# A change to a kernel

A Trainium2 kernel in raw Bass. Each change is traced through the code before it is run; then its result is given, and at the end why.

## The inputs

From the reference program:

~~~python
D_MODEL = 1024
BATCH = 1
SEQ = 1024
DEPTH = 1
CHUNK = 64
Q_BLOCK = 128
D_MIX = D_MODEL
GLA_WIDTH = D_MIX // 2
GLA_HEADS = 4
GLA_DV = GLA_WIDTH // GLA_HEADS
GLA_DK = GLA_DV // 2
GLA_LOWRANK = 16
GLA_TAU = 16.0
DIFF_WIDTH = D_MIX - GLA_WIDTH
DIFF_HEADS = 4
DIFF_DV = DIFF_WIDTH // DIFF_HEADS
DIFF_DQK = DIFF_DV // 2
ROPE_DIM = DIFF_DQK // 4
ROPE_THETA = 500000.0
MEM_LEN = 256
CROSS_HEADS = 4
CROSS_DH = D_MODEL // CROSS_HEADS
EPS = 1e-6
GLA_QK = GLA_HEADS * GLA_DK
DIFF_QK = DIFF_HEADS * 2 * DIFF_DQK
IN_SPLITS = (GLA_QK, GLA_QK, GLA_WIDTH, GLA_WIDTH, GLA_LOWRANK,
             DIFF_QK, DIFF_QK, DIFF_WIDTH, DIFF_WIDTH)
D_IN = 2 * GLA_QK + 2 * GLA_WIDTH + GLA_LOWRANK + 2 * DIFF_QK + 2 * DIFF_WIDTH
kernel_name = "hybrid_gla_diffattn_parallel_heads"
_drawn_inputs = setup_inputs
def setup_inputs(seed: int = 0) -> dict:
    key = jax.random.key(seed)
    ks = jax.random.split(key, 24)
    f32 = jnp.float32
    nrm = lambda k, shape, scale: jax.random.normal(k, shape, f32) * scale
    x = jax.random.normal(ks[0], (BATCH, SEQ, D_MODEL), f32)
    mem = jax.random.normal(ks[1], (BATCH, MEM_LEN, D_MODEL), f32)
    start = jax.random.randint(ks[2], (BATCH, 1), 0, 1024, dtype=jnp.int32)
    positions = (start + jnp.arange(SEQ, dtype=jnp.int32)[None, :]).astype(jnp.int32)
    return {
        "x": x,
        "mem": mem,
        "positions": positions,
        "norm_mix_w": 1.0 + nrm(ks[3], (DEPTH, D_MODEL), 0.02),
        "w_in": nrm(ks[4], (DEPTH, D_MODEL, D_IN), D_MODEL ** -0.5),
        "w_alpha2": nrm(ks[5], (DEPTH, GLA_LOWRANK, GLA_QK), GLA_LOWRANK ** -0.5),
        "b_alpha2": nrm(ks[6], (DEPTH, GLA_QK), 0.1),
        "gla_norm_w": 1.0 + nrm(ks[7], (DEPTH, GLA_DV), 0.02),
        "lam_q1": nrm(ks[8], (DEPTH, DIFF_DQK), 0.1),
        "lam_k1": nrm(ks[9], (DEPTH, DIFF_DQK), 0.1),
        "lam_q2": nrm(ks[10], (DEPTH, DIFF_DQK), 0.1),
        "lam_k2": nrm(ks[11], (DEPTH, DIFF_DQK), 0.1),
        "diff_norm_w": 1.0 + nrm(ks[12], (DEPTH, DIFF_DV), 0.02),
        "w_out": nrm(ks[13], (DEPTH, D_MIX, D_MODEL), D_MIX ** -0.5),
        "norm_cross_w": 1.0 + nrm(ks[14], (DEPTH, D_MODEL), 0.02),
        "norm_mem_w": 1.0 + nrm(ks[15], (DEPTH, D_MODEL), 0.02),
        "w_cq": nrm(ks[16], (DEPTH, D_MODEL, D_MODEL), D_MODEL ** -0.5),
        "w_ckv": nrm(ks[17], (DEPTH, D_MODEL, 2 * D_MODEL), D_MODEL ** -0.5),
        "w_co": nrm(ks[18], (DEPTH, D_MODEL, D_MODEL), D_MODEL ** -0.5),
        "final_norm_w": 1.0 + nrm(ks[19], (D_MODEL,), 0.02),
    }
def setup_inputs(seed=0):
    import zlib
    import numpy as np
    out = dict(_drawn_inputs(seed))
    spreads = {}
    factors = {'norm_mix_w': 3.011,
     'b_alpha2': 3.294,
     'gla_norm_w': 7.163,
     'lam_k1': 8.0,
     'lam_q2': 8.0,
     'diff_norm_w': 8.0,
     'norm_cross_w': 8.0,
     'norm_mem_w': 8.0,
     'final_norm_w': 2.838}
    for name, (base, spread) in spreads.items():
        noise = np.random.default_rng([zlib.crc32(name.encode()), seed]).standard_normal(out[name].shape)
        drawn = base * np.exp(spread * noise) if base else spread * noise
        out[name] = __import__('jax').numpy.asarray(drawn.astype(out[name].dtype))
    for name, factor in factors.items():
        out[name] = (out[name] * factor).astype(out[name].dtype)
    return out
~~~

## The kernel

This version passes the check below. Parts that the changes do not touch are left out, as marked.

~~~python
import math
from contextlib import ExitStack
import numpy as np
from concourse import mybir
F32 = mybir.dt.float32
F32R = mybir.dt.float32r
BF16 = mybir.dt.bfloat16
I32 = mybir.dt.int32
U32 = mybir.dt.uint32
ALU = mybir.AluOpType
ACT = mybir.ActivationFunctionType
AX = mybir.AxisListType
P = 128
S, D, M = 1024, 1024, 256
TT, KT, MT = S // P, D // P, M // P
EPS = 1e-6
CH = 64
GH, GDK, GDV, RANK = 4, 64, 128, 16
DH_N, DQK, DV = 4, 64, 128
XH, XD = 4, 256
ROPE, THETA = 16, 500000.0
LAM_INIT = 0.8 - 0.6 * math.exp(0.0)
NPAIR = GH // 2
NCH = S // CH
GLA_STEPS, DIFF_STEPS = NPAIR * TT, DH_N * TT
NEG = -1e30
C_GQ, C_GK, C_GV, C_GG, C_GA, C_DQ = 0, 256, 512, 1024, 1536, 1552
WC = 512
NW = 13
NRAW = 4
NSTAGE = 4
NV = 11
GROUPS = [("gqk",)] + [("gla", p) for p in range(NPAIR)] + [("diff", h) for h in range(DH_N)]
GROUPS += [("ck", 0), ("ck", 1), ("cv", 0), ("cv", 1), ("out", 0), ("out", 1)]
GROUPS += [("cq", 0), ("cq", 1), ("cq", 0), ("co", 0), ("co", 1), ("cq", 1), ("co", 0), ("co", 1)]
def group_stages():
    use = [[("G0", n, k) for n in range(2) for k in range(KT)]]
    use += [[("proj", p * TT + t) for t in range(TT)] for p in range(NPAIR)]
    use += [[("proj", GLA_STEPS + h * TT + t) for t in range(TT)] for h in range(DH_N)]
    use += [[("K", 4 * g + c) for c in range(4)] for g in range(2)]
    use += [[("V", g, m) for m in range(MT)] for g in range(2)]
    use += [[("X", g, t) for t in range(TT)] for g in range(2)]
    asked = [[[("Q", half, 2 * g + c // 2, c % 2) for c in range(4)] for g in range(2)] for half in range(2)]
    mapped = [[[("C", half, g, t) for t in range(TT // 2)] for g in range(2)] for half in range(2)]
    return use + [*asked[0], asked[1][0], *mapped[0], asked[1][1], *mapped[1]]
def stages():
    def tr(t):
        return [("tr", t, 0), ("tr", t, 1)]
    plan = [("zeros",), ("sq", 0), ("scale", 0), ("vec",), ("sq", 1), ("scale", 1), *tr(0), ("w", 0), ("sq", 2), ("scale", 2)]
    plan += [*tr(1), ("w", 1), ("sq", 3), ("scale", 3), *tr(2), ("const",), ("w", 2), *tr(3), ("w", 3), ("ga", 0)]
    plan += [("w", 4), ("sq", 4), ("scale", 4), ("G0", 0, 0), ("z", 0), ("sq", 5), ("scale", 5), ("w", 5), ("gate", 0)]
    plan += [("G0", 0, 1), *tr(4), ("w", 6), ("G0", 0, 2), *tr(5), ("gsum", 0), ("sq", 6), ("scale", 6), ("G0", 0, 3)]
    plan += [("w", 7), ("gexp", 0), ("sq", 7), ("scale", 7), ("G0", 0, 4), *tr(6), ("gdec", 0), ("G0", 0, 5), *tr(7), ("ang",)]
    plan += [("w", 8), ("G0", 0, 6), ("w", 9), ("G0", 0, 7), ("w", 10)] + [("G0e", 0, c) for c in range(4)]
    plan += [("ga", 1), ("sq", TT), ("scale", TT), ("w", 11), ("sin",), ("G0", 1, 0), ("z", 1), ("w", 12), ("gate", 1), ("G0", 1, 1)]
    plan += [("sq", TT + 1), ("scale", TT + 1), ("rope",), ("G0", 1, 2), *tr(TT), ("w", 13), ("gsum", 1), ("G0", 1, 3), ("w", 14)]
    plan += [("G0", 1, 4), *tr(TT + 1), ("gexp", 1), ("w", 15), ("gdec", 1), ("G0", 1, 5), ("G0", 1, 6)]
    plan += [("G0", 1, 7)] + [("G0e", 1, c) for c in range(4)]
    plan.append(("glaprep",))
    plan.extend([("proj", 0), ("qk", 0), ("kdT", 0)])
    for s in range(GLA_STEPS):
        if s:
            plan.append(("ovar", s - 1))
        plan.extend([("sc", s), ("kv", s)])
        if s + 1 < GLA_STEPS:
            plan.extend([("qk", s + 1), ("kdT", s + 1)])
        if s:
            plan.append(("ofin", s - 1))
        plan.extend([("proj", s + 1), ("o", s)])
    plan.extend([("ovar", GLA_STEPS - 1), ("proj", GLA_STEPS + 1), ("ofin", GLA_STEPS - 1), ("TQK", 0)])
    def turned_maps(i):
        return [("T", i, g) for g in range(i % TT // 4 + 1)]
    last = DIFF_STEPS - 1
    head3 = DIFF_STEPS - TT
    reloads = {head3 - 5: [("loadm", 0, 0), ("loadm", 1, 0)]}
    for t in range(TT):
        reloads[head3 - 3 + t] = [("MT", t, 0)] + ([("loadm", t + 2, 0)] if t < TT - 2 else [("loadm", t - 6, 1)])
    for t in range(4):
        reloads.setdefault(head3 + 3 + t, []).extend([("MT", t, 1), ("loadm", t + 2, 1)])
    plan.extend([("S", 0), ("E", 0), ("comb", 0), ("TQK", 1), ("proj", GLA_STEPS + 2)])
    for i in range(last):
        plan.append(("S", i + 1))
        plan.extend([("pvvar", i - 1)] if i else [])
        plan.extend(turned_maps(i))
        if i + 2 < DIFF_STEPS:
            plan.append(("TQK", i + 2))
        plan.extend([("pvfin", i - 1)] if i else [])
        plan.extend([("E", i + 1), ("comb", i + 1)])
        if i + 3 < DIFF_STEPS:
            plan.append(("proj", GLA_STEPS + i + 3))
        if i >= last - 2:
            plan.append(("K", i - last + 2))
        plan.append(("PV", i))
        if i >= last - 2:
            plan.append(("Ke", i - last + 2))
        plan.extend(reloads.get(i, []))
    plan.extend([("K", 2), *turned_maps(last), ("pvvar", last - 1), ("pvfin", last - 1), ("Ke", 2), ("K", 3), ("PV", last)])
    plan.extend([("Ke", 3), ("MT", 4, 1), ("loadm", 6, 1), ("pvvar", last), ("pvfin", last), ("K", 4), ("Ke", 4)])
    plan.extend([("MT", 5, 1), ("loadm", 7, 1)])
    plan.extend(("loadx", t) for t in range(2))
    plan.extend([("K", 5), ("Ke", 5), ("K", 6), ("Ke", 6), ("MT", 6, 1), ("K", 7), ("Ke", 7)])
    plan.extend([("V", 0, 0), ("MT", 7, 1), ("V", 0, 1), ("V", 1, 0), ("V", 1, 1)])
    plan.extend(("loadx", t) for t in range(2, TT))
    plan.append(("loadw",))
    for t in range(TT):
        plan.append(("X", 0, t))
    for t in range(TT):
        plan.extend([("X", 1, t), ("nsq", t)])
        if 1 <= t <= 4:
            plan.extend(("HT", t - 1, kk) for kk in range(2))
    def query(u, d):
        return ("Q", u // XH, u % XH, d)
    def split(u, d):
        return ("Qe", u // XH, u % XH, d)
    def head(kind, u):
        return (kind, u // XH, u % XH)
    def turned(u):
        return [(*head("PT", u), m) for m in range(MT)]
    def mixed_values(u):
        return [(*head("O", u), d) for d in range(2)]
    def attend(u):
        plan.extend([query(u + 1, 0), head("SC", u)] + (turned(u - 1) if u % XH else []))
        plan.extend([split(u + 1, 0), head("soft", u), query(u + 1, 1), split(u + 1, 1)])
        plan.extend(mixed_values(u - 1) if u % XH else [])
# ... lines 125 to 127 left out
    last = XH - 1
# ... lines 129 to 138 left out
    last = 2 * XH - 1
# ... lines 140 to 145 left out
def with_weights(plan):
    use = group_stages()
    place = {stage: n for n, stage in enumerate(plan)}
    def behind(stage):
        n = place[stage]
        if stage[0] == "proj" and stage[1] > GLA_STEPS:
            while plan[n][0] != "E":
                n += 1
        elif stage[0] == "proj":
            ends = ("o",)
            while n + 1 < len(plan) and not (plan[n][0] in ends and plan[n + 1][0] not in ends):
                n += 1
        elif stage[0] == "Q":
            n = place[("Qe", *stage[1:])]
        return plan[n]
    after = {}
    for g in range(2, len(use)):
        before = use[g - 1]
        early = NW - KT
        for k in range(KT):
            where = before[(k + 1) * len(before) // (early + 1)] if k < early and len(before) > 4 else (
                before[min(k // 2, len(before) - 2)] if k < early else before[-1])
            if k >= early and where[0] == "proj" and where[1] > GLA_STEPS:
                i = where[1] - GLA_STEPS - 3
                where = ("PV", i) if k == early else ("T", i + 1, (i + 1) % TT // 4)
                after.setdefault(where, []).append(("w", g * KT + k))
                continue
            after.setdefault(behind(where), []).append(("w", g * KT + k))
    out = []
    for stage in plan:
        out.append(stage)
        out.extend(sorted(after.get(stage, [])))
    order = [stage[1] for stage in out if stage[0] == "w"]
    assert order == sorted(order)
    return out
PLAN = with_weights(stages())
SEEN = {}
NTH = {}
for _stage in PLAN:
    SEEN[_stage[0]] = SEEN.get(_stage[0], 0) + 1
    NTH[_stage] = SEEN[_stage[0]]
def at(kind, *which):
    return NTH[(kind, *which)]
def rings(kinds):
    out = {}
    for stage in PLAN:
        if stage[0] in kinds:
            out[stage] = len(out)
    return out
TQK_BANK = [1, 7] + [7 if i % TT < 4 else 1 for i in range(DIFF_STEPS - 2)]
TR = rings({"T", "MT", "HT", "PT"})
RELOADS = [stage for stage in PLAN if stage[0] == "MT"]
RELOAD = {stage: n for n, stage in enumerate(RELOADS)}
PJ = rings({"K", "V", "X", "Q", "O", "C"})
PJ_BANKS = (0, 2, 3, 1)
GROUP_OF = {stage: g for g, use in enumerate(group_stages()) for stage in use}
FIRST_USE = {use[0] for use in group_stages()} | {("Ca", 1, 0, 0)}
LAST_USE = {use[-1] for use in group_stages()}
SPLIT = rings({"Ke", "V", "Qe", "O"})
def late_banks():
    bank = {stage: PJ_BANKS[n % 4] for stage, n in PJ.items()}
    for c, b in enumerate((0, 0, 0, 2, 3, 0, 2, 3)):
        bank[("K", c)] = b
    a, b, c, d = (PJ_BANKS[(PJ[("Q", 1, XH - 1, 0)] + n) % 4] for n in range(4))
    bank[("C", 1, 0, 0)], bank[("C", 1, 0, 1)], bank[("C", 1, 0, 2)] = a, 4, 5
    for h in (XH - 2, XH - 1):
        bank[("O", 1, h, 0)], bank[("O", 1, h, 1)] = ((b, c), (d, b))[h - XH + 2]
    later = [("C", 1, 0, 3)] + [("C", 1, 1, t) for t in range(4)]
    for stage, n in zip(later, (c, d, b, a, 4)):
        bank[stage] = n
    before, held = {}, {}
    for stage in PLAN:
        if stage[0] == "Ca":
            stage = ("C", *stage[1:])
        if stage in PJ and stage not in before:
            before[stage] = held.get(bank[stage])
            held[bank[stage]] = stage
    return bank, before
LATE_BANK, LATE_BEFORE = late_banks()
def own_signals(kinds):
    count, out = 0, {}
    for stage in PLAN:
        if stage[0] in kinds:
            count += stage not in LAST_USE
            out[stage] = count
    return out
PROJ_DONE = own_signals({"proj"})
LATE_DONE = own_signals({"K", "V", "X", "Q", "O", "C"})
def new_states(s):
    n = 2 * (s % TT) + 1
    return [n, n + 1] if n + 1 < NCH else [n]
def state_no(s, n):
    return s // TT * (NCH - 1) + n
def wait(eng, sem, value):
    if value > 0:
        eng.wait_ge(sem, value)
def build(nc, a, out):
    with ExitStack() as ctx:
        def sb(name, shape, dt=F32, stack=ctx):
            return stack.enter_context(nc.sbuf_tensor(name, shape, dt))
        def sem(name):
            return ctx.enter_context(nc.semaphore(name))
        bank0 = ctx.enter_context(nc.psum_tensor("bank0", [P, 512], F32))
        bank1 = ctx.enter_context(nc.psum_tensor("bank1", [P, 512], F32))
        wide = ctx.enter_context(nc.psum_tensor("banks2to5", [P, 4, 512], F32))
        last2 = ctx.enter_context(nc.psum_tensor("banks6to7", [P, 2, 512], F32))
        banks = [bank0[:, :], bank1[:, :]] + [wide[:, j, :] for j in range(4)] + [last2[:, j, :] for j in range(2)]
        actT_hi = sb("actT_hi", [P, KT, S], F32R)
        actT_lo = sb("actT_lo", [P, KT, S], F32R)
        w_hi = sb("w_hi", [P, NW, WC], F32R)
        w_lo = sb("w_lo", [P, NW, WC], F32R)
# ... lines 257 to 362 left out
        mixed = nc.dram_tensor("mixed", (S, D), F32, kind="Internal").ap()
# ... lines 364 to 391 left out
        pj_pe, pj_act, pj_dve = sem("proj_pe"), sem("proj_act"), sem("proj_dve")
# ... lines 393 to 397 left out
        ring_pe, ring_act, ring_dve = sem("turned_pe"), sem("turned_hi"), sem("turned_lo")
        tq_pe, tq_act, tq_dve = sem("diff_qkT_pe"), sem("diff_qkT_hi"), sem("diff_qkT_lo")
# ... lines 400 to 408 left out
        def weight_tile(n):
            kind, *which = GROUPS[n // KT]
            k = n % KT
            if kind == "gqk":
                return w_in[k, :, 0:WC], nw_mix[:, k:k + 1]
            if kind == "gla":
                both = w_in[k, :, C_GV:C_GA].rearrange("p (j c) -> p j c", j=2)
                return both[:, :, 256 * which[0]:256 * which[0] + 256], nw_mix[:, k:k + 1]
            if kind == "diff":
                four = w_in[k, :, C_DQ:C_DQ + 2048].rearrange("p (j c) -> p j c", j=4)
                return four[:, :, P * which[0]:P * which[0] + P], nw_mix[:, k:k + 1]
            at0 = WC * which[0]
            if kind == "ck":
                return w_of["w_ckv"][k, :, at0:at0 + WC], nw_mem[:, k:k + 1]
            if kind == "cv":
                return w_of["w_ckv"][k, :, D + at0:D + at0 + WC], nw_mem[:, k:k + 1]
            if kind == "out":
                return w_of["w_out"][k, :, at0:at0 + WC], scale_out[:, k // GH:k // GH + 1]
            if kind == "cq":
                return w_of["w_cq"][k, :, at0:at0 + WC], nw_cross[:, k:k + 1]
            return w_of["w_co"][k, :, at0:at0 + WC], None
        def cols(t, n=1):
            return slice(t * P, (t + n) * P)
        def input_dest(t, kk):
            hi, lo, c = (actT_hi, actT_lo, cols(t)) if t < TT else (memT_hi, memT_lo, cols(t - TT))
            return hi[:, 4 * kk:4 * kk + 4, c], lo[:, 4 * kk:4 * kk + 4, c]
        def ring_job(stage):
            kind, *w = stage
            ps = banks[6 + TR[stage] % 2]
            if kind == "T":
                i, g = w
                ps = banks[6 + g]
                n = min(4, i % TT + 1 - 4 * g)
                ps = ps[:, 0:n * P].rearrange("p (j c) -> p j c", j=n)
                return prT_hi[:, 4 * g:4 * g + n, :], prT_lo[:, 4 * g:4 * g + n, :], ps
            if kind == "PT":
                return cpT_hi[:, w[2], :], cpT_lo[:, w[2], :], ps
            t, kk = w
            c = cols(t if kind == "MT" else t % 4)
            return (actT_hi[:, 4 * kk:4 * kk + 4, c], actT_lo[:, 4 * kk:4 * kk + 4, c],
                    ps.rearrange("p (j c) -> p j c", j=4))
        def query_keys(i):
            c = cols(i % TT)
            return qkT_hi[:, :, c], qkT_lo[:, :, c], banks[TQK_BANK[i]][:, 0:256].rearrange("p (j c) -> p j c", j=2)
        def late_job(stage):
            kind, *w = stage
            ps = banks[LATE_BANK[stage]]
            if kind == "K":
                return ck_hi[:, w[0], :], ck_lo[:, w[0], :], ps[:, 0:M], None
            if kind == "V":
                c = slice(WC * w[0], WC * w[0] + WC)
                return cv_hi[:, w[1], c], cv_lo[:, w[1], c], ps, None
            if kind == "Q":
                return cq_hi[:, w[2], :], cq_lo[:, w[2], :], ps, XD ** -0.5
            d = 2 * w[1] + w[2]
            return actT_hi[:, d, 512:1024], actT_lo[:, d, 512:1024], ps, None
        def matmuls_done(stage):
            if stage in LAST_USE:
                return w_used, (GROUP_OF[stage] + 1) * KT
            if stage[0] == "proj":
                return pj_pe, PROJ_DONE[stage]
            return pr_pe, LATE_DONE[stage]
        block = ctx.enter_context(nc.Block())
        @block.sync
        def _(sp):
            def load_input(t):
                src = a["x"][0, cols(t), :] if t < TT else a["mem"][0, cols(t - TT), :]
                sp.dma_start(stage_in[:, t % NSTAGE, :], src).then_inc(d_stage[t % NSTAGE], 16)
            def load_weight(n):
                if n < len(GROUPS) * KT:
                    src, _ = weight_tile(n)
                    dst = w_raw[:, n % NRAW, :]
                    if len(src.shape) == 3:
                        dst = dst.rearrange("p (j c) -> p j c", j=src.shape[1])
                    sp.dma_start(dst, src).then_inc(d_raw[n % NRAW], 16)
# ... lines 484 to 507 left out
            for stage in PLAN:
# ... lines 509 to 525 left out
                elif kind == "pvfin":
                    i = w[0]
                    h, t = divmod(i, TT)
                    sp.wait_ge(pf_dve, at("pvfin", i))
                    sp.dma_start(mixed[cols(t), GH * GDV + P * h:GH * GDV + P * h + P],
                                 mix_out[:, P * (i % 4):P * (i % 4) + P]).then_inc(d_mixd[i % 4], 16)
                elif kind == "loadm":
                    t, kk = w
                    n = RELOAD[("MT", t, kk)]
                    if n >= 2:
                        sp.wait_ge(ring_pe, TR[RELOADS[n - 2]] + 1)
                    if kk == 0:
                        for j in range(2):
                            sp.wait_ge(d_mixg[j], 16 * GLA_STEPS // 2)
                    else:
                        i = DIFF_STEPS - TT + t
# ... lines 542 to 544 left out
                elif kind == "loadx":
                    if w[0] == 0:
                        sp.wait_ge(pf_dve, DIFF_STEPS)
                    sp.dma_start(x_res[:, w[0], :], a["x"][0, cols(w[0]), :]).then_inc(d_xres[w[0]], 16)
                elif kind == "loadw":
                    for j in range(4):
                        sp.wait_ge(d_mixd[j], 16 * DIFF_STEPS // 4)
                    sp.dma_start(tile_b[:, :], a["final_norm_w"].partition_broadcast(P)).then_inc(d_fw, 16)
                elif kind == "fin":
# ... lines 554 to 568 left out
            def rsqrt(dst, src, n, sem_in, value, sem_out):
                pool.wait_ge(sem_in, value)
                pool.tensor_tensor(dst, src, neg_half[:, 0:n], ALU.pow).then_inc(sem_out, 1)
# ... lines 572 to 589 left out
        def _(act):
            steps = [0]
            def then_wait(ins):
                steps[0] += 1
                ins.then_inc(act_step, 1)
                act.wait_ge(act_step, steps[0])
            squared = []
            def square(src, total, sem_done, value):
                if squared:
                    act.wait_ge(*squared.pop())
                n = src.shape[-1]
                act.activation(junk[:, 0:n], src, ACT.Square, accum_out=total).then_inc(sem_done, 1)
                squared.append((sem_done, value))
            def copy(dst, src, scale=1.0):
                return act.activation(dst, src, ACT.Copy, scale=scale)
            for stage in PLAN:
# ... lines 606 to 619 left out
                elif kind == "w":
                    n = w[0]
                    act.wait_ge(d_raw[n % NRAW], 16 * (n // NRAW + 1))
                    wait(act, w_used, n - NW + 1)
                    if n == 0:
                        act.wait_ge(vec_dve, 1)
# ... lines 626 to 667 left out
                elif kind == "proj" and w[0] < GLA_STEPS:
# ... lines 669 to 673 left out
                    if s:
                        act.wait_ge(pj_dve, s)
                    act.activation(tanh_g[:, :], bank0[:, 256:512], ACT.Tanh, scale=0.5).then_inc(pj_act, 1)
                elif kind == "sc":
                    s = w[0]
# ... lines 679 to 694 left out
                elif kind == "proj":
                    s = w[0]
                    i = s - GLA_STEPS
                    act.wait_ge(*matmuls_done(stage))
                    wait(act, tq_pe, i - 1)
                    copy(qk_tok[:, i % 2, :, ROPE:DQK],
                         bank0[:, 0:256].rearrange("p (j c) -> p j c", j=4)[:, :, ROPE:DQK])
                    wait(act, pv_pe, i - NV + TT)
                    copy(dv2[:, i % NV, 0, :], bank0[:, 256:384])
                    act.wait_ge(pj_dve, s)
                    act.activation(tanh_g[:, 0:P], bank0[:, 384:512], ACT.Tanh, scale=0.5).then_inc(pj_act, 1)
                elif kind == "TQK":
                    i = w[0]
                    act.wait_ge(tq_pe, i + 1)
                    if i == 0:
                        act.wait_ge(qk_dve, GLA_STEPS)
                        act.wait_ge(kd_pe, GLA_STEPS)
                    wait(act, s_pe, i)
                    hi, _, ps = query_keys(i)
                    copy(hi, ps).then_inc(tq_act, 1)
                elif kind in ("T", "MT", "HT", "PT"):
                    act.wait_ge(ring_pe, TR[stage] + 1)
                    if stage == ("T", 0, 0):
                        act.wait_ge(of_dve, GLA_STEPS)
                    elif kind == "T":
                        act.wait_ge(pv_pe, w[0])
                    elif kind == "MT":
                        act.wait_ge(*matmuls_done(("proj", GLA_STEPS + DIFF_STEPS - TT + w[0])))
                    elif kind == "HT":
                        act.wait_ge(*matmuls_done(("X", 1, w[0]) if w[0] < 4 else ("Q", 0, 3, 1)))
# ... lines 725 to 729 left out
                elif kind == "E":
# ... lines 731 to 733 left out
                    if i:
                        act.wait_ge(ring_pe, TR[("T", i - 1, (i - 1) % TT // 4)] + 1)
                    for m in range(2):
                        last = act.activation(
# ... lines 738 to 762 left out
                elif kind == "soft":
                    u = at("soft", *w)
                    act.wait_ge(x_max, u)
                    if u > 1:
                        act.wait_ge(ring_pe, TR[("PT", *divmod(u - 2, XH), 1)] + 1)
                    else:
                        act.wait_ge(ring_pe, TR[("MT", TT - 1, 1)] + 1)
                    for j in range(4):
                        t = 4 * w[0] + j
# ... lines 772 to 781 left out
        def _(dve):
            steps = [0]
            def then_wait(ins):
                steps[0] += 1
                ins.then_inc(dve_step, 1)
                dve.wait_ge(dve_step, steps[0])
            def lo_part(dst, src, hi, scale=None):
                if scale is None:
                    return dve.tensor_tensor(dst, src, hi.bitcast(F32), ALU.subtract)
                return dve.scalar_tensor_tensor(dst, src, scale, hi.bitcast(F32), ALU.mult, ALU.subtract)
            for stage in PLAN:
# ... lines 793 to 815 left out
                elif kind == "ang":
# ... lines 817 to 838 left out
                    dve.tensor_scalar(ang2[:, :, :, :], ang2[:, :, :, :], 3.1415925, -3.1415925,
                                      ALU.min, ALU.max).then_inc(dve_c, 1)
                elif kind == "rope":
                    dve.wait_ge(act_c, 1)
# ... lines 843 to 876 left out
                elif kind == "gsum":
# ... lines 878 to 886 left out
                    G = g_l[:, :, :].rearrange("p a (j c) -> p (a j) c", c=CH)
# ... lines 888 to 895 left out
                elif kind == "G0e":
# ... lines 897 to 900 left out
                    if g0 == 7:
                        dve.wait_ge(w_used, KT)
                    else:
                        dve.wait_ge(g0_pe, g0 + 1)
# ... lines 905 to 933 left out
                elif kind == "proj" and w[0] < GLA_STEPS:
                    s = w[0]
                    dve.wait_ge(pj_act, s + 1)
                    lo_part(v2[:, s % 2, 1, :], bank0[:, 0:256], v2[:, s % 2, 0, :]).then_inc(v_dve, 1)
                    wait(dve, of_dve, s - 1)
                    dve.scalar_tensor_tensor(gate[:, 256 * (s % 2):256 * (s % 2) + 256], tanh_g[:, :], 1.0,
                                             bank0[:, 256:512], ALU.add, ALU.mult).then_inc(pj_dve, 1)
                elif kind == "sc":
                    s = w[0]
# ... lines 943 to 949 left out
                elif kind == "kv":
# ... lines 951 to 953 left out
                    for n in new_states(s):
                        kv = banks[4 + (n - 1) % 2][:, 0:256]
                        no = state_no(s, n)
                        wait(dve, st_dve, no - 1 if n > 1 else 0)
                        if n == 1:
                            dve.tensor_copy(state[:, 1, :], kv).then_inc(st_dve, 1)
# ... lines 960 to 987 left out
                elif kind == "proj":
# ... lines 989 to 994 left out
                    lo_part(dv2[:, i % NV, 1, :], bank0[:, 256:384], dv2[:, i % NV, 0, :])
                    dve.wait_ge(of_dve, GLA_STEPS - (i < 2))
                    wait(dve, pf_dve, i - 3)
                    dve.scalar_tensor_tensor(gate[:, P * (i % 4):P * (i % 4) + P], tanh_g[:, 0:P], 1.0,
                                             bank0[:, 384:512], ALU.add, ALU.mult)
# ... lines 1000 to 1002 left out
                    cs, sn = (x[:, t, :].unsqueeze(1).to_broadcast([P, 4, ROPE]) for x in (rope_c, rope_s))
                    wait(dve, tq_pe, i - 1)
                    dve.tensor_tensor(rot_s[:, :, 0:h], ps[:, :, h:ROPE], sn[:, :, 0:h], ALU.mult)
                    dve.tensor_tensor(rot_s[:, :, h:ROPE], ps[:, :, 0:h], sn[:, :, h:ROPE], ALU.mult)
                    then_wait(dve.tensor_tensor(rot_c[:, :, :], ps[:, :, 0:ROPE], cs, ALU.mult))
                    dve.tensor_tensor(rot, rot_c[:, :, :], rot_s[:, :, :], ALU.add).then_inc(pj_dve, 1)
                elif kind == "TQK":
                    hi, lo, ps = query_keys(w[0])
                    dve.wait_ge(tq_act, w[0] + 1)
                    lo_part(lo, ps, hi).then_inc(tq_dve, 1)
                elif kind in ("T", "MT", "HT", "PT"):
                    hi, lo, ps = ring_job(stage)
                    dve.wait_ge(ring_act, TR[stage] + 1)
                    lo_part(lo, ps, hi).then_inc(ring_dve, 1)
                elif kind == "S":
                    i = w[0]
# ... lines 1019 to 1047 left out
                elif kind == "pvfin":
                    i = w[0]
                    dve.wait_ge(pv_pool, i + 1)
                    if i < 4:
                        dve.wait_ge(d_mixg[i // 2], 16 * GLA_STEPS // 2)
                    else:
                        dve.wait_ge(d_mixd[i % 4], 16 * (i // 4))
# ... lines 1055 to 1098 left out
        def _(pe):
            def mm3(dst, l_hi, l_lo, r_hi, r_lo, start, stop):
                pe.matmul(dst, l_hi, r_hi, start=start, stop=False)
                pe.matmul(dst, l_hi, r_lo, start=False, stop=False)
                return pe.matmul(dst, l_lo, r_hi, start=False, stop=stop)
            def project(stage, dst, stationary, moving, first=0, end=KT):
                g = GROUP_OF[("C", *stage[1:]) if stage[0] == "Ca" else stage]
                for k in range(first, end):
                    n = g * KT + k
                    if stage in FIRST_USE:
                        pe.wait_ge(w_dve, n + 1)
                    slot = n % NW
                    l_hi, l_lo = stationary(k, slot)
                    r_hi, r_lo = moving(k, slot)
                    last = mm3(dst, l_hi, l_lo, r_hi, r_lo, k == 0, k == KT - 1)
                    if stage in LAST_USE:
                        last.then_inc(w_used, 1)
                return last
            def signal(ins, stage, sem_done):
                if stage not in LAST_USE:
                    ins.then_inc(sem_done, 1)
            def weights(c, n=P):
                return lambda k, slot: (w_hi[:, slot, c:c + n], w_lo[:, slot, c:c + n])
            def activations(c):
                return lambda k, slot: (actT_hi[:, k, c], actT_lo[:, k, c])
            def memory_tokens(c):
                return lambda k, slot: (memT_hi[:, k, c], memT_lo[:, k, c])
            def late_bank(stage):
                if LATE_BEFORE[stage] is not None:
                    pe.wait_ge(pr_dve, PJ[LATE_BEFORE[stage]] + 1)
                return banks[LATE_BANK[stage]]
            def turn(stage, parts):
                kind, *w = stage
                if kind == "T":
                    wait(pe, ring_dve, TR[("T", w[0], 0)])
                else:
                    wait(pe, ring_dve, TR[stage] - 1)
                ps = banks[6 + (w[1] if kind == "T" else TR[stage] % 2)]
                for j, src in enumerate(parts):
                    last = pe.transpose(ps[:, cols(j)], src, ident[:, :])
                last.then_inc(ring_pe, 1)
            for stage in PLAN:
                kind, *w = stage
                if kind == "vec":
                    pe.wait_ge(pool_c, 4)
                    pe.wait_ge(d_vec, 16 * 7)
                    pe.wait_ge(pos_dve, 1)
                    pe.transpose(banks[2][:, 0:28], vec_rows[:, :], ident[0:28, 0:28])
                    pe.transpose(banks[2][:, 28:36], pos_rows[:, :], ident[0:TT, 0:TT]).then_inc(vec_pe, 1)
                elif kind == "tr":
                    t, kk = w
                    pe.wait_ge(scaled, at("scale", t))
                    wait(pe, tr_dve, at(*stage) - 2)
                    for j in range(4):
                        last = pe.transpose(banks[kk][:, cols(j)], stage_in[:, t % NSTAGE, cols(4 * kk + j)],
                                            ident[:, :])
                    last.then_inc(tr_pe, 1)
                elif kind == "ga":
                    n = w[0]
                    pe.wait_ge(dve_c, 1)
                    pe.wait_ge(tr_dve, at("tr", 4 * n + 3, 1))
                    wait(pe, z_act, n)
                    c = slice(512 * n, 512 * n + 512)
                    for k in range(KT):
                        pe.matmul(banks[3], ga_both[:, k, :], actT_hi[:, k, c], start=k == 0, stop=False)
                        last = pe.matmul(banks[3], ga_both[:, k, :], actT_lo[:, k, c], start=False, stop=k == KT - 1)
                    last.then_inc(ga_pe, 1)
                elif kind == "z":
# ... lines 1167 to 1171 left out
                elif kind == "G0":
# ... lines 1173 to 1178 left out
                    for c in range(4):
                        if k == 0:
                            wait(pe, g0_dve, 4 * n + c - 3)
                        last = mm3(banks[4 + c], w_hi[:, k, cols(c)], w_lo[:, k, cols(c)],
                                   actT_hi[:, k, t], actT_lo[:, k, t], k == 0, k == KT - 1)
                        if k == KT - 1 and n + c < 4:
                            last.then_inc(g0_pe, 1)
                    if n == 1:
                        last.then_inc(w_used, 1)
                elif kind == "kdT":
                    s = w[0]
                    p, t = divmod(s, TT)
                    if s == 0:
                        pe.wait_ge(g0_dve, 8)
                    wait(pe, kd_dve, s)
                    pe.transpose(bank1[:, 0:P], k_end[:, p, cols(t)], ident[:, :]).then_inc(kd_pe, 1)
                elif kind == "proj":
                    s = w[0]
                    wait(pe, pj_dve, s)
                    if s == 0:
                        pe.wait_ge(tr_dve, at("tr", TT + 1, 1))
                    last = project(stage, bank0[:, :], activations(cols(s % TT)),
                                   lambda k, slot: (w_hi[:, slot, :], w_lo[:, slot, :]))
                    signal(last, stage, pj_pe)
                elif kind == "sc":
                    s = w[0]
                    pe.wait_ge(qk_dve, s + 1)
                    wait(pe, sc_cp, s)
                    if s == 0:
                        pe.wait_ge(z_act, 2)
                    j = s % 2
                    parts = ((k_hi, q_hi), (k_hi, q_lo), (k_lo, q_hi))
                    for m, (l, r) in enumerate(parts):
                        for hh in range(2):
                            rows = slice(GDK * hh, GDK * hh + GDK)
                            last = pe.matmul(banks[2 + hh][:, 0:P], l[rows, j, :], r[rows, j, 0:4:3, :],
                                             start=m == 0, stop=m == 2)
                    last.then_inc(sc_pe, 1)
                elif kind == "kv":
                    s = w[0]
                    j = s % 2
                    pe.wait_ge(kd_dve, s + 1)
                    pe.wait_ge(v_dve, s + 1)
                    wait(pe, st_dve, state_no(s - 1, new_states(s - 1)[-1]) if s else 0)
                    if s == 0:
                        pe.wait_ge(g0_dve, 8)
                    parts = ((ke_hi, 0), (ke_hi, 1), (ke_lo, 0))
                    for m, (l, half) in enumerate(parts):
                        for c in range(len(new_states(s))):
                            rows = slice(CH * c, CH * c + CH)
# ... lines 1229 to 1231 left out
                elif kind == "o":
# ... lines 1233 to 1236 left out
                    pe.wait_ge(stl_dve, state_no(s, 2 * t + 1))
                    wait(pe, o_sum, s)
                    if s == 0:
                        pe.wait_ge(g0_dve, 8)
# ... lines 1241 to 1260 left out
                elif kind == "TQK":
                    i = w[0]
                    pe.wait_ge(pj_dve, GLA_STEPS + i + 1)
                    wait(pe, tq_dve, i)
                    if TQK_BANK[i] == 1:
                        wait(pe, pv_sum, i - 2)
                    elif i >= 2:
                        wait(pe, ring_dve, TR[("T", i - 2, 0)])
                    if i == 0:
                        pe.wait_ge(kd_dve, GLA_STEPS)
                    if i == 1:
                        pe.wait_ge(o_sum, GLA_STEPS)
                    tok = qk_tok[:, i % 2, :, :].rearrange("p (j m) c -> p j (m c)", j=2)
                    for j in range(2):
                        last = pe.transpose(banks[TQK_BANK[i]][:, cols(j)], tok[:, j, :], ident[:, :])
                    last.then_inc(tq_pe, 1)
                elif kind == "S":
                    i = w[0]
                    t = i % TT
                    n = P * (t + 1)
                    pe.wait_ge(tq_dve, i + 1)
                    wait(pe, s_act, i)
                    if i == 0:
                        pe.wait_ge(dve_c, 1)
                        pe.wait_ge(st_dve, state_no(GLA_STEPS - 1, NCH - 1))
                    for g in range(0, n, 512):
                        keys = slice(g, min(g + 512, n))
                        parts = ((qkT_hi, qkT_hi), (qkT_hi, qkT_lo), (qkT_lo, qkT_hi))
                        for m, (l, r) in enumerate(parts):
                            for half in range(2):
                                rows = slice(DQK * half, DQK * half + DQK)
# ... lines 1292 to 1301 left out
                elif kind == "T":
                    i, g = w
                    pe.wait_ge(s_dve, i + 1)
                    if g:
                        pe.wait_ge(tq_dve, i + 2 if i + 1 < DIFF_STEPS else DIFF_STEPS)
                    turn(stage, [prob[:, 0, cols(b)] for b in range(4 * g, min(4 * g + 4, i % TT + 1))])
                elif kind == "PV":
                    i = w[0]
                    t = i % TT
                    pe.wait_ge(ring_dve, TR[("T", i, t // 4)] + 1)
                    wait(pe, pv_sum, i)
                    pe.wait_ge(tq_dve, min(i + 3, DIFF_STEPS))
                    for b in range(t + 1):
                        v = (i - t + b) % NV
                        pe.matmul(bank1[:, 0:256], prT_hi[:, b, :], dv2[:, v, :, :].rearrange("p a c -> p (a c)"),
                                  start=b == 0, stop=False)
                        last = pe.matmul(bank1[:, 0:P], prT_lo[:, b, :], dv2[:, v, 0, :], start=False, stop=b == t)
                    last.then_inc(pv_pe, 1)
                elif kind == "K":
                    ps = late_bank(stage)
                    if w[0] == 0:
                        pe.wait_ge(pj_dve, GLA_STEPS + DIFF_STEPS)
                    if w[0] == 3:
                        pe.wait_ge(s_act, DIFF_STEPS)
                    last = project(stage, ps[:, 0:M], weights(P * (w[0] % 4)), memory_tokens(slice(0, M)))
                    signal(last, stage, pr_pe)
                elif kind == "V":
                    if LATE_BANK[stage] == 1:
                        pe.wait_ge(pv_sum, DIFF_STEPS)
                    last = project(stage, late_bank(stage), memory_tokens(cols(w[1])),
                                   lambda k, slot: (w_hi[:, slot, :], w_lo[:, slot, :]))
                    signal(last, stage, pr_pe)
                elif kind == "MT":
                    n = RELOAD[stage]
                    pe.wait_ge(d_tile[n % 2], 16 * (n // 2 + 1))
                    turn(stage, [tile_a[:, cols(4 * (n % 2) + j)] for j in range(4)])
                elif kind == "X":
                    g, t = w
                    if g == 0:
                        pe.wait_ge(ring_dve, TR[("MT", t, 1)] + 1)
                    last = project(stage, late_bank(stage), activations(cols(t)),
                                   lambda k, slot: (w_hi[:, slot, :], w_lo[:, slot, :]))
                    signal(last, stage, pr_pe)
                elif kind == "HT":
# ... lines 1346 to 1348 left out
                elif kind == "Q":
                    half, h, d = w
                    pe.wait_ge(ring_dve, TR[("HT", 4 * half + 3, 1)] + 1)
                    last = project(stage, late_bank(stage), weights(P * (2 * (h % 2) + d)),
                                   activations(slice(0, 512)))
                    signal(last, stage, pr_pe)
                elif kind == "SC":
                    half, h = w
                    pe.wait_ge(pr_dve, PJ[("Q", half, h, 1)] + 1)
                    wait(pe, x_act, at(*stage) - 1)
                    for t in range(4):
                        for d in range(2):
# ... lines 1361 to 1368 left out
                elif kind == "O":
                    half, h, d = w
                    pe.wait_ge(ring_dve, TR[("PT", half, h, 1)] + 1)
                    ps = late_bank(stage)
                    c = slice(XD * h + P * d, XD * h + P * d + P)
# ... lines 1374 to 1377 left out
                elif kind in ("Ca", "C"):
                    half, g, t = w
                    open_already = kind == "C" and ("Ca", *w) in NTH
                    def outputs(k, slot):
                        if kind == "Ca" and k == 0:
                            pe.wait_ge(pr_dve, PJ[("O", half, 1, 1)] + 1)
                        if kind == "C" and k % 2 == 0:
                            pe.wait_ge(pr_dve, PJ[("O", half, k // 2, 1)] + 1)
                        return actT_hi[:, k, 512 + P * t:640 + P * t], actT_lo[:, k, 512 + P * t:640 + P * t]
# ... lines 1387 to 1393 left out
NAMES = ["x", "mem", "positions", "norm_mix_w", "w_in", "w_alpha2", "b_alpha2", "gla_norm_w", "lam_q1", "lam_k1",
         "lam_q2", "lam_k2", "diff_norm_w", "w_out", "norm_cross_w", "norm_mem_w", "w_cq", "w_ckv", "w_co",
         "final_norm_w"]
def kernel(**inputs):
# ... lines 1398 to 1401 left out
    for name in NAMES:
        array = np.ascontiguousarray(inputs[name])
        arrays[f"in_{name}"] = array
        args[name] = nc.dram_tensor(f"in_{name}", array.shape, mybir.dt.from_np(array.dtype),
                                    kind="ExternalInput").ap()
    out = nc.dram_tensor("out", (1, S, D), F32, kind="ExternalOutput").ap()
# ... lines 1408 to 1411 left out
~~~

## The check

Each version is built for the chip and then run in the instruction-level simulator with its race detector on. The run must end, and the outputs must be finite and agree with the reference within bounds. A version can fail by a data race, a semaphore race, a deadlock, NaN or inf, wrong values, a read of memory that it has not written, or a refusal by the build. The simulator fills memory that was never written with NaN and refuses most reads of bytes that still belong to an earlier tile.

## Change 1, to the kernel above

~~~diff
--- before.py
+++ after.py
@@ -70,13 +70,12 @@
     plan.extend([("ovar", GLA_STEPS - 1), ("proj", GLA_STEPS + 1), ("ofin", GLA_STEPS - 1), ("TQK", 0)])
     def turned_maps(i):
         return [("T", i, g) for g in range(i % TT // 4 + 1)]
+    def turned_tile(n):
+        more = [("loadm", (n + 2) % TT, (n + 2) // TT)] if n + 2 < 2 * TT else []
+        return [("MT", n % TT, n // TT), *more]
     last = DIFF_STEPS - 1
-    head3 = DIFF_STEPS - TT
-    reloads = {head3 - 5: [("loadm", 0, 0), ("loadm", 1, 0)]}
-    for t in range(TT):
-        reloads[head3 - 3 + t] = [("MT", t, 0)] + ([("loadm", t + 2, 0)] if t < TT - 2 else [("loadm", t - 6, 1)])
-    for t in range(4):
-        reloads.setdefault(head3 + 3 + t, []).extend([("MT", t, 1), ("loadm", t + 2, 1)])
+    n_turned = 0
+    plan.extend([("loadm", 0, 0), ("loadm", 1, 0)])
     plan.extend([("S", 0), ("E", 0), ("comb", 0), ("TQK", 1), ("proj", GLA_STEPS + 2)])
     for i in range(last):
         plan.append(("S", i + 1))
@@ -87,20 +86,29 @@
         plan.extend([("pvfin", i - 1)] if i else [])
         plan.extend([("E", i + 1), ("comb", i + 1)])
         if i + 3 < DIFF_STEPS:
+            if i + 3 > DIFF_STEPS - TT:
+                plan.append(("proja", GLA_STEPS + i + 3))
+                plan.extend(turned_tile(n_turned))
+                n_turned += 1
             plan.append(("proj", GLA_STEPS + i + 3))
+        if i == last - 2:
+            plan.append(("K", 0))
         if i >= last - 2:
-            plan.append(("K", i - last + 2))
+            plan.extend(turned_tile(n_turned))
+            n_turned += 1
         plan.append(("PV", i))
-        if i >= last - 2:
-            plan.append(("Ke", i - last + 2))
-        plan.extend(reloads.get(i, []))
-    plan.extend([("K", 2), *turned_maps(last), ("pvvar", last - 1), ("pvfin", last - 1), ("Ke", 2), ("K", 3), ("PV", last)])
-    plan.extend([("Ke", 3), ("MT", 4, 1), ("loadm", 6, 1), ("pvvar", last), ("pvfin", last), ("K", 4), ("Ke", 4)])
-    plan.extend([("MT", 5, 1), ("loadm", 7, 1)])
-    plan.extend(("loadx", t) for t in range(2))
-    plan.extend([("K", 5), ("Ke", 5), ("K", 6), ("Ke", 6), ("MT", 6, 1), ("K", 7), ("Ke", 7)])
-    plan.extend([("V", 0, 0), ("MT", 7, 1), ("V", 0, 1), ("V", 1, 0), ("V", 1, 1)])
-    plan.extend(("loadx", t) for t in range(2, TT))
+        if i == last - 2:
+            plan.append(("Ke", 0))
+    plan.extend([("K", 1), *turned_maps(last), ("pvvar", last - 1), ("pvfin", last - 1), ("Ke", 1), ("K", 2)])
+    plan.extend([("PV", last), ("Ke", 2), ("pvvar", last), ("K", 3), ("pvfin", last), ("Ke", 3)])
+    plan.extend(("loadx", t) for t in range(TT))
+    fill = [[("K", c), ("Ke", c)] for c in range(4, 8)] + [[("V", g, m)] for g in range(2) for m in range(MT)]
+    for more in fill:
+        plan.extend(more)
+        if n_turned < 2 * TT:
+            plan.extend(turned_tile(n_turned))
+            n_turned += 1
+    assert n_turned == 2 * TT
     plan.append(("loadw",))
     for t in range(TT):
         plan.append(("X", 0, t))
@@ -194,6 +202,10 @@
     return out
 TQK_BANK = [1, 7] + [7 if i % TT < 4 else 1 for i in range(DIFF_STEPS - 2)]
 TR = rings({"T", "MT", "HT", "PT"})
+def ring_bank(stage):
+    if stage[0] == "T":
+        return 6 + stage[2]
+    return 7 if stage[0] == "MT" else 6 + TR[stage] % 2
 RELOADS = [stage for stage in PLAN if stage[0] == "MT"]
 RELOAD = {stage: n for n, stage in enumerate(RELOADS)}
 PJ = rings({"K", "V", "X", "Q", "O", "C"})
@@ -204,7 +216,7 @@
 SPLIT = rings({"Ke", "V", "Qe", "O"})
 def late_banks():
     bank = {stage: PJ_BANKS[n % 4] for stage, n in PJ.items()}
-    for c, b in enumerate((0, 0, 0, 2, 3, 0, 2, 3)):
+    for c, b in enumerate((0, 0, 2, 3, 0, 2, 3, 0)):
         bank[("K", c)] = b
     a, b, c, d = (PJ_BANKS[(PJ[("Q", 1, XH - 1, 0)] + n) % 4] for n in range(4))
     bank[("C", 1, 0, 0)], bank[("C", 1, 0, 1)], bank[("C", 1, 0, 2)] = a, 4, 5
@@ -434,10 +446,9 @@
             return hi[:, 4 * kk:4 * kk + 4, c], lo[:, 4 * kk:4 * kk + 4, c]
         def ring_job(stage):
             kind, *w = stage
-            ps = banks[6 + TR[stage] % 2]
+            ps = banks[ring_bank(stage)]
             if kind == "T":
                 i, g = w
-                ps = banks[6 + g]
                 n = min(4, i % TT + 1 - 4 * g)
                 ps = ps[:, 0:n * P].rearrange("p (j c) -> p j c", j=n)
                 return prT_hi[:, 4 * g:4 * g + n, :], prT_lo[:, 4 * g:4 * g + n, :], ps
@@ -1131,9 +1142,12 @@
                 kind, *w = stage
                 if kind == "T":
                     wait(pe, ring_dve, TR[("T", w[0], 0)])
+                elif kind == "MT":
+                    wait(pe, ring_dve, TR[stage])
+                    pe.wait_ge(tq_dve, min(RELOAD[stage] + DIFF_STEPS - TT + 1, DIFF_STEPS))
                 else:
                     wait(pe, ring_dve, TR[stage] - 1)
-                ps = banks[6 + (w[1] if kind == "T" else TR[stage] % 2)]
+                ps = banks[ring_bank(stage)]
                 for j, src in enumerate(parts):
                     last = pe.transpose(ps[:, cols(j)], src, ident[:, :])
                 last.then_inc(ring_pe, 1)
@@ -1198,8 +1212,14 @@
                     if s == 0:
                         pe.wait_ge(tr_dve, at("tr", TT + 1, 1))
                     last = project(stage, bank0[:, :], activations(cols(s % TT)),
-                                   lambda k, slot: (w_hi[:, slot, :], w_lo[:, slot, :]))
+                                   lambda k, slot: (w_hi[:, slot, :], w_lo[:, slot, :]),
+                                   KT // 2 if ("proja", s) in NTH else 0)
                     signal(last, stage, pj_pe)
+                elif kind == "proja":
+                    s = w[0]
+                    wait(pe, pj_dve, s)
+                    project(("proj", s), bank0[:, :], activations(cols(s % TT)),
+                            lambda k, slot: (w_hi[:, slot, :], w_lo[:, slot, :]), 0, KT // 2)
                 elif kind == "sc":
                     s = w[0]
                     pe.wait_ge(qk_dve, s + 1)
@@ -1321,7 +1341,7 @@
                     ps = late_bank(stage)
                     if w[0] == 0:
                         pe.wait_ge(pj_dve, GLA_STEPS + DIFF_STEPS)
-                    if w[0] == 3:
+                    if w[0] == 2:
                         pe.wait_ge(s_act, DIFF_STEPS)
                     last = project(stage, ps[:, 0:M], weights(P * (w[0] % 4)), memory_tokens(slice(0, M)))
                     signal(last, stage, pr_pe)
~~~

### Trace

1. The hunks in order.
- `stages`: `reloads` goes. `turned_tile(n)` gives MT (n%8, n//8) plus loadm n+2. loadm (0,0) and (1,0) move before S(0).
- Loop: `proja` plus a reload come before the split proj. K0 stays at i=29, and K1 to K3 move past the loop. All eight loadx come before K4. Reloads are interleaved with K4..K7 and V.
- `ring_bank`: T uses bank 6+g, MT always bank 7, HT and PT keep parity.
- K banks become 0,0,2,3,0,2,3,0.
- `ring_job` and `turn` use `ring_bank`. MT waits on `ring_dve` and `tq_dve`.
- PE: proj starts at k=4 if split, and `proja` does k 0..3 in bank0.
- The `s_act` wait moves from K3 to K2.

2. Count of reloads. `i + 3 > DIFF_STEPS - TT` together with i+3<32 gives i=22..28, so n=0..6. `i >= last - 2` gives i=29 and 30, so n=7 and 8. `fill` has eight entries, and n=9..15 uses seven of them. The total is 16, so the assert holds. Each MT appears once, and loadm runs 0,1 first, then n+2 right after MT n, up to 15.

3. Is actT overwritten while proj still needs it? MT n<8 writes token tile n. At i=22+n, proj(GLA+24+n) was issued one iteration earlier, and ACT waits on `matmuls_done(("proj", GLA_STEPS + DIFF_STEPS - TT + w[0]))`. First trip: MT(0,0) waits for proj 24, while the open proj 25 reads tile 1. Middle trip: MT(3,0) waits for proj 27, and proj 28 reads tile 4. MT(7,0) at i=29 waits for proj 31 through `w_used` 56. DVE writes lo only after `ring_act`. The tiles never coincide.

4. Does the split lose or double matmuls or signals? `project(("proj", s), ..., 0, KT // 2)` runs k=0..3 with start at k=0. The second call runs k=4..7 with stop at k=7. Proj 31 is in LAST_USE, so its halves add four `w_used` each, 8 in all, reaching 56. The others signal `pj_pe` only in the second half, and PROJ_DONE counts kind "proj" only. FIRST_USE for head 3 is proj 24, which is not split. `proja` repeats `wait(pe, pj_dve, s)`, so ACT and DVE have left bank0.

5. Does the MT transpose disturb the open group in bank0? On trn2 a 4-byte transpose with its flag clears written-bits only in its own bank and quadrants (the Trainium skill, "PSUM — Partial Sum Buffer"). MT writes bank 7. Nothing else between the halves writes bank0, so the partial sum survives.

6. Is bank 7 free at MT? In the diff phase its users are T(i,1), earlier MTs, TQK 1 and, for j ≥ 2, TQK j with (j-2)%8<4. `wait(pe, ring_dve, TR[stage])` covers every earlier T and MT. For TQK: n=0 at i=22 waits `tq_dve` ≥ 25, so TQK(24) has drained. n=3 at i=25 waits 28, meaning TQK(27), which uses bank 7. n=7 waits min(32,32), and later ones wait 32. Each awaited TQK(i+2) stands earlier in the same iteration, so no cycle appears here.

7. Is MT drained before the next user of bank 7? A bank-7 TQK(i+2) waits `ring_dve` for `TR[("T", i, 0)]`, which counts the previous iteration's MT. When T(i,1) exists (i%8≥4), TQK(i+2) is in bank 1. T(i,1) waits on the same ring count and on `tq_dve` i+2. For T(31,1), the count includes MT(0,1). T(i,0) in bank 6 waits for every earlier ring job. These edges cover both directions.

8. The first HT may pick bank 7 with only `TR - 1`. Before it, X(0,7) makes PE wait `ring_dve` ≥ TR[MT(7,1)]+1, so the last MT has drained. HT and PT then alternate by parity.

9. K banks. K0 in bank 0 waits `pj_dve` 48. K1 waits `pr_dve` for K0, and Ke0 sits at i=29. K2 is the first in bank 2 and has `s_act` 32; E(31) is at i=30, earlier in the plan. K3 in bank 3 follows on PE. K4 waits for K1, K5 for K2, K6 for K3, K7 for K4, each with its Ke already in the plan. V(0,0) has PJ 8, bank 0, and waits for K7. V(0,1) in bank 2 waits for K5, and V(1,0) in bank 3 waits for K6. V(1,1) in bank 1 has `pv_sum` 32. The Ke bodies are left out.

10. Does weight order still pass the assert? For group 7, w56..60 hang behind E stages after head-3 projs, w61 on PV28, and w62 and w63 on T(29,1). For group 8, w64 and w65 go after K0, w66 and w67 after K1, w68 after K2, and w69..71 after K3. The order is increasing. w68 needs `w_used` 56, which proj 31 supplies. w69 needs 57, and K3 as LAST_USE supplies it before that stage. `behind` for proj 47 still finds E(31) or an earlier E.

11. Reload data. loadm (t,0) waits `d_mixg` 128 on both semaphores; ofin 15 stands before the moved loads, so the GLA half of mixed is complete. loadm(0,1) follows MT n=6 at i=28 and needs pvfin(24), placed at i=25. loadm(2,1) at i=30 needs pvfin(26). loadm(7,1) comes with n=13, after pvfin(31). The kk=1 wait is left out except `i = DIFF_STEPS - TT + t`, which does not depend on the order. The half of `tile_a` is n%2, and loadm n≥2 waits `ring_pe` for MT n-2, so MT has read it. `d_tile` values 16*(n//2+1) follow RELOAD order.

12. Does loading `tile_a` sixteen-odd steps sooner hit another owner? Allocation and other uses are left out. The printed wait proves GLA output done, which also orders that phase's readers; nothing printed in the diff phase touches `tile_a` apart from MT. It stays a residual risk.

13. loadx. The first waits `pf_dve` 32, which implies PV(31), hence all T and prob reads. Tiles 2..7 now precede V, but no printed wait tied them to V before. Each has its own `d_xres`. SP blocks only on events from the same or earlier plan stages.

14. Could queues lock? SP at loadm n+2 waits for MT n. PE at MT n waits for loadm n, T and TQK drains, all earlier. ACT waits for proj 24+n%8, earlier. Every new wait points backwards in PLAN, and each engine walks PLAN in order. `proja` matches only PE's new branch in the printed code; Pool and some SP branches are unseen.

15. Weighing: no fault follows from the printed lines. The riskiest new access is MT in bank 7 against TQK, closed by `min(RELOAD[stage] + DIFF_STEPS - TT + 1, DIFF_STEPS)` one way and `TR[("T", i - 2, 0)]` the other. What remains is aliasing of `tile_a` or `x_res` in unseen lines. The forecast is a pass.

Verdict before the run: it passes the check (chance of passing: 86 in 100).

### Result

The version passed the check.

## Why change 1 passed

A near version failed with a data race:

~~~text
PsumBankConflict: PSUM bank conflict (core 0): PE WRITE(banks6to7) and the earlier DVE READ(banks6to7) both use PSUM bank 7, partitions 0-31, and nothing orders them: the earlier instruction is DVE instruction #851 and engine PE is only synchronized with DVE instructions through #850.
Prior Instruction I-4394 : DVE TensorTensor wait:S[turned_hi]>=37 out=[dt.float32r@prT_lo_set+512:[[1024, 128], [1, 512]]] in=[dt.float32@banks6to7_set+512:[[1024, 128], [1, 512]], dt.float32@prT_hi_set+512:[[1024, 128], [1, 512]]] op=AluOpType.subtract  update:S[turned_lo]++1
[cut]
~~~

From that version to this one:

~~~diff
--- before.py
+++ after.py
@@ -203,4 +203,8 @@
 TQK_BANK = [1, 7] + [7 if i % TT < 4 else 1 for i in range(DIFF_STEPS - 2)]
 TR = rings({"T", "MT", "HT", "PT"})
+def ring_bank(stage):
+    if stage[0] == "T":
+        return 6 + stage[2]
+    return 7 if stage[0] == "MT" else 6 + TR[stage] % 2
 RELOADS = [stage for stage in PLAN if stage[0] == "MT"]
 RELOAD = {stage: n for n, stage in enumerate(RELOADS)}
@@ -443,8 +447,7 @@
         def ring_job(stage):
             kind, *w = stage
-            ps = banks[6 + TR[stage] % 2]
+            ps = banks[ring_bank(stage)]
             if kind == "T":
                 i, g = w
-                ps = banks[6 + g]
                 n = min(4, i % TT + 1 - 4 * g)
                 ps = ps[:, 0:n * P].rearrange("p (j c) -> p j c", j=n)
@@ -1140,7 +1143,10 @@
                 if kind == "T":
                     wait(pe, ring_dve, TR[("T", w[0], 0)])
+                elif kind == "MT":
+                    wait(pe, ring_dve, TR[stage])
+                    pe.wait_ge(tq_dve, min(RELOAD[stage] + DIFF_STEPS - TT + 1, DIFF_STEPS))
                 else:
                     wait(pe, ring_dve, TR[stage] - 1)
-                ps = banks[6 + (w[1] if kind == "T" else TR[stage] % 2)]
+                ps = banks[ring_bank(stage)]
                 for j, src in enumerate(parts):
                     last = pe.transpose(ps[:, cols(j)], src, ident[:, :])
~~~

The easiest break was bank 7 passing from a turned probability map to a reload. Count the ring: 12 T stages per head put T(22,0) and T(22,1) at 32 and 33, the first MT at 34, T(23,0) and T(23,1) at 35 and 36, and MT(1,0) at 37.

In the near version MT took bank `6 + TR[stage] % 2`, so number 37 landed in bank 7, straight after T(23,1) there. Its wait, `wait(pe, ring_dve, TR[stage] - 1)`, asked for 36, while DVE's read for T(23,1) supplies increment 37. The message fits: the DVE subtract waits `turned_hi` >= 37, reads the second half of `banks6to7`, and PE is ordered only through the DVE instruction before it. It does not name the PE instruction, so MT(1,0) is the likely writer.

Parity alternates only if every ring stage follows it, but T takes bank `6 + g`. This version fixes MT to bank 7 and waits for `TR[stage]`, so every earlier ring job has drained. The added `tq_dve` wait covers the query-key transposes that share bank 7. The near version's run does not test that wait separately. The rule is in the message: two engines' accesses to one bank and quadrant need an order. The PSUM page of the Trainium skill says the same of the chip.

The trace in hindsight. Step 6 decided it: `wait(pe, ring_dve, TR[stage])` covers every earlier T and MT, which is exactly the edge the near version lacked. The weighing stressed the TQK pair instead, a real neighbour but not the pair that raced.

Step 1, "K1 to K3 move past the loop": only K1 moves out of the loop, since K2 and K3 already stood past it.

Step 10, "`behind` for proj 47 still finds E(31) or an earlier E": it is never called for proj 47, since k = 0..4 picks proj 41, 42, 44, 45 and 46 and k = 5..7 takes the `continue` branch.

Step 12, "sixteen-odd steps sooner": the first loads stood at the end of iteration 19 (24 - 5) and now precede iteration 0, so 20 iterations.

Steps 9, 11, 12 and 14 rested partly on left-out lines. The pass settles those doubts for the simulator only: no reported conflict on `tile_a`, the K banks or the queues.

To carry over. When a stage of a shared ring is moved between stages that choose their bank by another rule, number the ring by hand and check that its wait covers the last user of the bank it really gets, not the one that parity suggests.
